# A change to a kernel

A Trainium2 kernel in Tile for eight cores. Each change is traced through the code before it is run; then its result is given, and at the end why.

## The inputs

From the reference program:

~~~python
D_MODEL = 1024
BATCH = 1
SEQ = 1024
DEPTH = 1
GDN_HEADS = 4
GDN_HEAD_DIM = 128
GDN_WIDTH = GDN_HEADS * GDN_HEAD_DIM
GDN_CONV = 4
GDN_CHUNK = 64
NSA_Q_HEADS = 8
NSA_KV_HEADS = 2
NSA_HEAD_DIM = 64
NSA_WIDTH = NSA_Q_HEADS * NSA_HEAD_DIM
NSA_KV_WIDTH = NSA_KV_HEADS * NSA_HEAD_DIM
NSA_CMP_LEN = 32
NSA_CMP_STRIDE = 16
NSA_CMP_HIDDEN = 256
NSA_SEL_LEN = 64
NSA_TOPN = 16
NSA_WINDOW = 512
NSA_QBLOCK = 64
NSA_FORCE_SCORE = 1e4
NEG_INF = -1e30
MIX_WIDTH = GDN_WIDTH + NSA_WIDTH
IN_SIZES = (GDN_WIDTH, GDN_WIDTH, GDN_WIDTH, GDN_WIDTH, GDN_HEADS, GDN_HEADS,
            NSA_WIDTH, NSA_KV_WIDTH, NSA_KV_WIDTH, NSA_KV_WIDTH, NSA_KV_WIDTH,
            NSA_KV_WIDTH, NSA_KV_WIDTH, 3 * NSA_Q_HEADS)
IN_WIDTH = 4 * GDN_WIDTH + 2 * GDN_HEADS + NSA_WIDTH + 6 * NSA_KV_WIDTH + 3 * NSA_Q_HEADS
D_FF = 2816
LN_EPS = 1e-5
RMS_EPS = 1e-6
L2_EPS = 1e-6
DN_ALPHA = (2 * DEPTH) ** 0.25
DN_BETA = (8 * DEPTH) ** -0.25
~~~

The reference program's inputs, by name, type and shape, before any split over the cores:

~~~text
x: bfloat16 [1, 1024, 1024]
ln1_g: bfloat16 [1, 1024]
ln1_b: bfloat16 [1, 1024]
ffn1_wg: bfloat16 [1, 1024, 2816]
ffn1_wu: bfloat16 [1, 1024, 2816]
ffn1_wd: bfloat16 [1, 2816, 1024]
w_in: bfloat16 [1, 1024, 3360]
gdn_conv_w: bfloat16 [1, 4, 1536]
gdn_a_log: bfloat16 [1, 4]
gdn_dt_bias: bfloat16 [1, 4]
gdn_norm_w: bfloat16 [1, 128]
nsa_cmp_pos_k: bfloat16 [1, 32, 64]
nsa_cmp_pos_v: bfloat16 [1, 32, 64]
nsa_cmp_k_w1: bfloat16 [1, 2048, 256]
nsa_cmp_k_w2: bfloat16 [1, 256, 64]
nsa_cmp_v_w1: bfloat16 [1, 2048, 256]
nsa_cmp_v_w2: bfloat16 [1, 256, 64]
w_out: bfloat16 [1, 1024, 1024]
ln2_g: bfloat16 [1, 1024]
ln2_b: bfloat16 [1, 1024]
ffn2_wg: bfloat16 [1, 1024, 2816]
ffn2_wu: bfloat16 [1, 1024, 2816]
ffn2_wd: bfloat16 [1, 2816, 1024]
ln3_g: bfloat16 [1, 1024]
ln3_b: bfloat16 [1, 1024]
~~~

## The kernel

This version passes the check below. Parts that the changes do not touch are left out, as marked.

~~~python
import numpy as np
import concourse.bass as bass
from concourse import mybir
from concourse.libnrt import PhysicalAddress, get_dma_mask_from_physical, logical_to_physical_core_id
from concourse.kernels.custom_comms.operand import DstId, remote_transfer
BF = mybir.dt.bfloat16
F32 = mybir.dt.float32
ACT = mybir.ActivationFunctionType
ALU = mybir.AluOpType
AX = mybir.AxisListType
NEG = -1e30
ALPHA = 2.0 ** 0.25
G8 = [list(range(8))]
G2 = [[0, 1], [2, 3], [4, 5], [6, 7]]
def input_shard_spec():
    return {
        "x": (None, ("core_a", "core_b"), None),
        "ffn1_wg": (None, None, "hbm"),
        "ffn1_wu": (None, None, "hbm"),
        "ffn1_wd": (None, "hbm", None),
        "ffn2_wg": (None, None, "hbm"),
        "ffn2_wu": (None, None, "hbm"),
        "ffn2_wd": (None, "hbm", None),
    }
def _consts():
# ... lines 26 to 28 left out
    ident = np.eye(128)
# ... lines 30 to 38 left out
    U = (i[:, None] <= i[None, :]).astype(bf)
# ... lines 40 to 56 left out
def kernel(tc, ins, outs):
# ... lines 58 to 67 left out
    pid_v = nc.vector.partition_id()
    half = pid_sp % 2
    with tc.manual_schedule(engines={mybir.EngineType.SP, mybir.EngineType.PE, mybir.EngineType.DVE, mybir.EngineType.Activation}), tc.sbuf_pool(name="wreg", bufs=1) as wp, tc.sbuf_pool(name="sb", bufs=1) as sb, \
# ... lines 71 to 73 left out
        def place(pool, base, phase, shape, dt, name, bufs=1):
            o = cur.get(phase, base)
            n = int(np.prod(shape[1:])) * mybir.dt.size(dt)
            n = (n + 31) // 32 * 32
            cur[phase] = o + n * bufs
            return lambda: pool.tile(list(shape), dt, name=name, tag=f"{phase}_{name}", offset=o, bufs=bufs)
        def ovt(phase, shape, dt, name):
            return place(ov, 0, f"ov{phase}", shape, dt, name)()
        def bank(name="pb", shape=(128, 512), dt=F32, tag="pb"):
            return pp.tile(list(shape), dt, name=name, tag=tag, bufs=4)
        def nbank(name="pn", shape=(128, 512), dt=F32):
            return bank(name, shape, dt, "pn")
        xo = ovt(1, [128, 2, 1024], BF, "xo")
        nc.sync.dma_start(out=xo[:, 0, :], in_=ins["x"][0, bass.ds(half * 128, 128), :])
        nc.sync.dma_start(out=xo[:, 1, :], in_=ins["x"][0, bass.ds(128 - half * 128, 128), :])
        cb = sb.tile([128, 12 * 128], BF, name="cb")
        nc.scalar.dma_start(out=cb[:, 0:128], in_=cb_d[:, 0:128])
        ident = cb[:, 0:128]
        trim, trimT, wm, wmT = (cb[:, 128 * (1 + k):128 * (2 + k)] for k in range(4))
        def lev(l):
            return cb[:, 128 * (5 + l):128 * (6 + l)]
        FC = [(0, 256), (256, 640), (640, 1024), (1024, 1408)]
        def load_ffn(L, behind=None, between=lambda n: None):
            wg, wu, off = [], [], 0
            for n, (a, b) in enumerate(FC):
                for lst, nm in ((wg, "wg"), (wu, "wu")):
                    t = wp.tile([128, 8, b - a], BF, name=f"{L}{nm}{n}", offset=off)
                    off += 8 * (b - a) * 2
                    dma = nc.sync.dma_start(out=t[:], in_=ins[f"{L}_{nm}"][0, :, a:b].rearrange("(k p) f -> p k f", p=128))
                    if behind is not None and len(wu) == 0 and len(wg) == 0:
                        after(dma, behind)
                    lst.append(t)
                between(n)
            wd = []
            for n, (a, b) in enumerate(((0, 6), (6, 11))):
                t = wp.tile([128, b - a, 1024], BF, name=f"{L}wd{n}", offset=off)
                off += (b - a) * 2048
                nc.sync.dma_start(out=t[:], in_=ins[f"{L}_wd"][0, a * 128:b * 128, :].rearrange("(k p) f -> p k f", p=128))
                wd.append(t)
            return wg, wu, wd
        U = sb.tile([128, 128], BF, name="U")
        mc = sb.tile([128, 64], BF, name="mc")
        mct = sb.tile([64, 128], BF, name="mct")
        cw = place(ov, 22016, "ov_cw", [4, 1536], BF, "cw")()
        lnr = rot.tile([32, 128], BF, name="lnr", bufs=1)
        pos = sb.tile([32, 2, 64], BF, name="pos")
        ga = sb.tile([128, 8], BF, name="ga")
        nw = sb.tile([128, 128], BF, name="nw")
        w2 = sb.tile([128, 2, 2, 64], BF, name="w2c")
        kall = sb.tile([128, 8, 2, 2, 128], BF, name="kall")
        vall = sb.tile([128, 8, 2, 2, 65], BF, name="vall")
        kwin = sb.tile([128, 4, 2, 128], BF, name="kwin")
        for t in (kall[64:128, :, 0], kwin[64:128]):
            nc.gpsimd.memset(t, 0.0)
        def small_loads(n):
# ... lines 129 to 141 left out
            if n == 3:
                dma(out=pos[:, 0, :], in_=ins["nsa_cmp_pos_k"][0, :, :])
                dma(out=pos[:, 1, :], in_=ins["nsa_cmp_pos_v"][0, :, :])
                for kd, s in enumerate("kv"):
                    dma(out=w2[:, kd], in_=ins[f"nsa_cmp_{s}_w2"][0, :, :].rearrange("(t r) d -> r t d", r=128))
                dma(out=kall[64:66, :, 0], in_=krow_d[bass.ds(pid_sp, 1), :, :].rearrange("o r (a c d) -> (o r) a c d", a=8, c=2))
                dma(out=kwin[64:66], in_=wrow_d[bass.ds(pid_sp, 1), :, :].rearrange("o r (a c d) -> (o r) a c d", a=4, c=2))
        W1 = load_ffn("ffn1", between=small_loads)
        R2 = 67584
        off = R2
        CH = [(2056, 3360), (1536, 2056), (512, 1024), (0, 512), (1024, 1536)]
        win = []
        for n, (a, b) in enumerate(CH):
            t = wp.tile([128, 8, b - a], BF, name=f"win{n}", offset=off)
            off += 8 * (b - a) * 2
            win.append(t)
        def load_win(n):
            a, b = CH[n]
            return nc.sync.dma_start(out=win[n][:], in_=ins["w_in"][0, :, a:b].rearrange("(k p) f -> p k f", p=128))
        def wcol(k, a, n):
            for i, (lo, hi) in enumerate(CH):
                if lo <= a and a + n <= hi:
                    return win[i][:, k, a - lo:a - lo + n]
            raise AssertionError
        lnp = {}
        def load_ln(nm):
            for s in ("g", "b"):
                t = sb.tile([128, 1024], BF, name=f"{nm}{s}", tag=f"ln{s}")
                nc.sync.dma_start(out=t[:], in_=ins[f"{nm}_{s}"][0:1, :].partition_broadcast(128))
                lnp[nm, s] = t
        def after(dma, inst):
            tc.add_manual_dep(dma.ins, inst.ins.name, mybir.DependencyInfo(mybir.DependencyClass.Sync, mybir.DependencyReason.DATA), reason="load pacing")
        load_ln("ln1")
        load_win(0)
        load_win(1)
        kown = sb.tile([128, 2, 2, 128], BF, name="kown")
        nc.gpsimd.memset(kown[64:128], 0.0)
        nc.gpsimd.memset(kown[64:66], 1.0)
        nc.gpsimd.memset(kown[64:65], 0.0)
        qT = sb.tile([128, 2, 4, 128], BF, name="qT")
        nc.gpsimd.memset(qT[64:128], 0.0)
        nc.gpsimd.memset(qT[64:65], 1.0)
        kcmp = sb.tile([128, 2, 64], BF, name="kcmp")
# ... lines 185 to 187 left out
        vown = sb.tile([128, 2, 2, 65], BF, name="vown")
        nc.gpsimd.memset(vown[:, :, :, 64:65], 1.0)
        vcmp = sb.tile([64, 2, 65], BF, name="vcmp")
        nc.gpsimd.memset(vcmp[:, :, 64:65], 1.0)
        mhalf = sb.tile([128, 8], F32, name="mhalf")
        nc.gpsimd.memset(mhalf[:], -0.5)
        ones_b = sb.tile([128, 128], BF, name="ones_b")
        nc.gpsimd.memset(ones_b[:], 1.0)
        one_b = sb.tile([128, 1], BF, name="one_b")
        nc.gpsimd.memset(one_b[:], 1.0)
        nm2 = sb.tile([128, 2, 3, 4, 2], BF, name="nm2")
        nc.gpsimd.memset(nm2[:], 1.0)
        def fslice(lst, f):
            for (a, b), t in zip(FC, lst):
                if a <= f * 128 < b:
                    return t, f * 128 - a
        def ffn(W, aT, hT, yo, early, hook=lambda f0: None):
            wg, wu, wd = W
            open_ = {}
            def up(f0, lo, hi):
# ... lines 208 to 215 left out
                if hi == 2:
                    pg, pu = open_.pop(f0)
                    sg = rot.tile([128, 2, 2, 128], BF, name="sg", tag="sg")
# ... lines 219 to 266 left out
        ea = sb.tile([128, 4], F32, name="ea")
        xa = ovt(1, [128, 1024], F32, "xa")
        cwT = sb.tile([128, 48, 1], BF, name="cwT")
        lnT = sb.tile([128, 4, 8], F32, name="lnT")
        dg = [place(wp, 0, "r1_mid", [128, 16, 128], BF, f"dg{i}") for i in range(3)]
        def setup(f0):
            if f0 == 0:
                nc.scalar.activation(ea[:], ga[:, 0:4], ACT.Exp)
            if f0 == 2:
                nc.vector.tensor_scalar(out=xa[:], in0=xo[:, 0, :], scalar1=2.0 * ALPHA, scalar2=None, op0=ALU.mult)
            if f0 == 4:
                pcw = nbank("pcw", (128, 12, 4), BF)
                for c in range(12):
                    nc.tensor.transpose(pcw[:, c, :], cw[:, c * 128:(c + 1) * 128], ident[0:4, 0:4])
                nc.vector.tensor_copy(out=cwT[:, :, 0], in_=pcw[:].rearrange("p a b -> p (a b)"))
                plr = nbank("plr", (128, 32), BF)
                nc.tensor.transpose(plr[:], lnr[:], ident[0:32, 0:32])
                nc.vector.tensor_copy(out=lnT[:].rearrange("p a b -> p (a b)"), in_=plr[:])
            i = {6: 0, 8: 1, 10: 2}.get(f0)
            if i is not None:
                dg[i] = dg[i]()
                nc.vector.tensor_tensor(out=dg[i][:], in0=ident.unsqueeze(1).broadcast_to([128, 16, 128]), in1=cwT[:, 16 * i:16 * i + 16].broadcast_to([128, 16, 128]), op=ALU.mult)
        ym = ffn(W1, lambda k, lo, hi: xT[:, k, lo * 128:hi * 128], hT1, yo, 0, setup)
        p2p(yr[:], lambda me: [(me ^ 1, yo[:], yr[:])])
        eps_of = {"ln1": 4e-5, "ln2": 1e-5, "ln3": 4e-5}
        def norm(y, halves, nm):
            st = rot.tile([128, 2, 6], F32, name="bnst", tag="bnst")
            for n in range(2):
                halves(n)
                nc.vector.bn_stats(out=st[:, n, :], in_=y[:, n * 512:(n + 1) * 512])
            mv = rot.tile([128, 2], F32, name="mv", tag="mv")
            nc.vector.bn_aggr(out=mv[:], in_=st[:])
            rs = rot.tile([128, 2], F32, name="rs", tag="rs")
            nc.vector.tensor_scalar(out=rs[:, 0:1], in0=mv[:, 1:2], scalar1=eps_of[nm], scalar2=None, op0=ALU.add)
            nc.gpsimd.tensor_tensor(out=rs[:, 0:1], in0=rs[:, 0:1], in1=mhalf[:, 0:1], op=ALU.pow)
            nc.vector.scalar_tensor_tensor(out=rs[:, 1:2], in0=mv[:, 0:1], scalar=-1.0, in1=rs[:, 0:1], op0=ALU.mult, op1=ALU.mult)
            xh = rot.tile([128, 1024], BF, name="xh", tag="xh", bufs=1)
            nc.scalar.activation(xh[:, 0:384], y[:, 0:384], ACT.Identity, scale=rs[:, 0:1], bias=rs[:, 1:2])
            nc.vector.tensor_scalar(out=xh[:, 384:1024], in0=y[:, 384:1024], scalar1=mv[:, 0:1], scalar2=rs[:, 0:1], op0=ALU.subtract, op1=ALU.mult)
            return xh
        def affine(xbf, xh, nm):
            nc.vector.tensor_tensor(out=xbf[:], in0=xh[:], in1=lnp[nm, "g"][:], op=ALU.mult)
            nc.vector.tensor_tensor(out=xbf[:], in0=xbf[:], in1=lnp[nm, "b"][:], op=ALU.add)
        def affine_T(dst, xh, i):
            pts = [bank("pt", (128, 4, 128), BF) for _ in range(2)]
            for k in (4, 0, 5, 1, 6, 2, 7, 3):
                nc.tensor.transpose(pts[k // 4][:, k % 4, :], xh[:, k * 128:(k + 1) * 128], ident)
            for k in (4, 0, 5, 1, 6, 2, 7, 3):
                g, b = lnT[:, i, k:k + 1], lnT[:, i + 1, k:k + 1]
                if k < 4:
                    nc.scalar.activation(dst(k), pts[0][:, k, :], ACT.Identity, scale=g, bias=b)
                else:
                    nc.vector.tensor_scalar(out=dst(k), in0=pts[1][:, k - 4, :], scalar1=g, scalar2=b, op0=ALU.mult, op1=ALU.add)
        y1 = ovt(1, [128, 1024], F32, "y1")
        got = nc.vector.tensor_tensor(out=xa[:], in0=xa[:], in1=yr[:], op=ALU.add)
        after(load_win(2), got)
        load_win(3)
        xh = norm(y1, lambda n: nc.vector.tensor_tensor(out=y1[:, n * 512:(n + 1) * 512], in0=ym[n][:], in1=xa[:, n * 512:(n + 1) * 512], op=ALU.add), "ln1")
        hal = ovt(2, [128, 10, 8, 19], BF, "hal")
        nc.vector.memset(hal[:, 0], 0.0)
        nc.vector.memset(hal[:, 9], 0.0)
        kc2 = ovt(2, [128, 2, 3, 144], BF, "kc2")
        x1T = sb.tile([128, 8, 147], BF, name="x1T")
        affine_T(lambda k: x1T[:, k, 3:131], xh, 0)
        hs = sb.tile([128, 8, 19], BF, name="hs")
        nc.vector.tensor_copy(out=hs[:, :, 0:16], in_=x1T[:, :, 3:19])
        nc.vector.tensor_copy(out=hs[:, :, 16:19], in_=x1T[:, :, 128:131])
        def allgather(dsts_srcs):
            with tc.collective(replica_groups=G8, shared_outs=[d for d, _ in dsts_srcs], sems=1) as cc:
                tot = 0
                for d, s in dsts_srcs:
                    tot += cc.remote_dma_broadcast_einops(d, s, remote_sem=cc.sems[0], repeat="R p f -> S p R f")
                cc.wait_inc(cc.sems[0], tot, acquire=[d for d, _ in dsts_srcs])
        allgather([(hal[:, 1:9].rearrange("p r k t -> p r (k t)"), hs[:].rearrange("p k t -> p (k t)"))])
        xown = lambda k: x1T[:, k, 3:131]
# ... lines 342 to 348 left out
        for i, c in enumerate((2952, 3208)):
            for k in range(8):
                nc.tensor.matmul(pv[:, i].rearrange("p a b -> p (a b)"), lhsT=xown(k), rhs=wcol(k, c, 128), start=(k == 0), stop=(k == 7))
        nc.scalar.copy(out=vown[:, :, :, 0:64], in_=pv[:])
        allgather([(kall[0:64].rearrange("p r a b c -> p r (a b c)"), kown[0:64].rearrange("p a b c -> p (a b c)")),
                   (vall[:].rearrange("p r a b c -> p r (a b c)"), vown[:].rearrange("p a b c -> p (a b c)"))])
        pga = bank("pga", (128, 32))
        for i, (c, n) in enumerate(((2048, 8), (3336, 24))):
            for k in range(8):
                nc.tensor.matmul(pga[:, 8 * i:8 * i + n], lhsT=xown(k), rhs=wcol(k, c, n), start=(k == 0), stop=(k == 7))
        pq = nbank("pq", (128, 4, 128))
        for j in range(4):
            for k in range(8):
                nc.tensor.matmul(pq[:, j, :], lhsT=wcol(k, 2056 + j * 128, 128), rhs=xown(k), start=(k == 0), stop=(k == 7))
        tt = sb.tile([128, 32], F32, name="tt")
        nc.vector.tensor_scalar(out=tt[:], in0=pga[:], scalar1=-1.0, scalar2=None, op0=ALU.mult)
        nc.vector.tensor_tensor(out=tt[:, 4:8], in0=pga[:, 4:8], in1=ga[:, 4:8], op=ALU.add)
        sp = sb.tile([128, 32], F32, name="sp")
        nc.scalar.activation(sp[:], tt[:], ACT.Softplus)
        qv = qT[0:64].rearrange("p v (j h) t -> p (v j) h t", h=2)
        nc.scalar.mul(out=qv[:, :, 0, :], in_=pq[0:64], mul=0.125)
        g = sb.tile([128, 4], F32, name="g")
        nc.vector.scalar_tensor_tensor(out=g[:], in0=sp[:, 4:8], scalar=-1.0, in1=ea[:], op0=ALU.mult, op1=ALU.mult)
        def split3(x, n, name):
            t = sb.tile([128, 3, n], BF, name=name)
            r = sb.tile([128, n], F32, name=name + "r")
            nc.vector.tensor_copy(out=t[:, 0], in_=x)
            for i in (1, 2):
                nc.vector.tensor_tensor(out=r[:], in0=(x if i == 1 else r[:]), in1=t[:, i - 1], op=ALU.subtract)
                nc.vector.tensor_copy(out=t[:, i], in_=r[:])
            return t
        g3 = split3(g[:], 4, "g3")
        ar = sb.tile([128, 5, 4], F32, name="ar")
        nc.vector.tensor_scalar(out=ar[:, 0], in0=sp[:, 0:4], scalar1=-1.0, scalar2=None, op0=ALU.mult)
        def cumulate():
            pgc = bank("pgc", (128, 2, 4))
            for r, w in enumerate((U, ones_b)):
                for i in range(3):
                    nc.tensor.matmul(pgc[:, r, :], lhsT=w[:], rhs=g3[:, i], start=(i == 0), stop=(i == 2))
            nc.vector.tensor_copy(out=ar[:, 3:5], in_=pgc[:])
            nc.vector.tensor_tensor(out=ar[:, 1], in0=ar[:, 0], in1=ar[:, 3], op=ALU.add)
            nc.vector.tensor_tensor(out=ar[:, 2], in0=ar[:, 4], in1=ar[:, 3], op=ALU.subtract)
            nc.vector.tensor_scalar(out=ngc[:], in0=ar[:, 3], scalar1=-1.0, scalar2=None, op0=ALU.mult)
            v8 = sb.tile([128, 2, 4], F32, name="v8")
            nc.vector.tensor_copy(out=v8[:, 0], in_=ar[:, 1])
            nc.vector.tensor_copy(out=v8[:, 1], in_=ar[:, 3])
            return split3(v8[:].rearrange("p a b -> p (a b)"), 8, "v3")
        ngc = sb.tile([128, 4], F32, name="ngc")
        zs = sb.tile([128, 4, 128], BF, name="zs")
        def project_z():
            pz = bank("pz")
            for k in range(8):
                nc.tensor.matmul(pz[:], lhsT=xown(k), rhs=wcol(k, 1536, 512), start=(k == 0), stop=(k == 7))
            nc.scalar.activation(zs[:].rearrange("p h d -> p (h d)"), pz[:], ACT.Silu)
            nc.vector.tensor_tensor(out=zs[:], in0=zs[:], in1=nw[:].unsqueeze(1).broadcast_to([128, 4, 128]), op=ALU.mult)
        mid = lambda shape, dt, name, bufs=1: place(wp, 0, "r1_mid", shape, dt, name, bufs=bufs)
        t3 = lambda shape, dt, name: place(ov, 8192, "ov3", shape, dt, name)()
        w1 = mid([128, 2, 16, 256], BF, "w1c")()
        cv = mid([128, 12, 128], BF, "cv")()
        raw = ovt(2, [128, 12, 131], BF, "raw")
        nc.vector.tensor_scalar(out=qv[:, :, 1, :], in0=pq[64:128], scalar1=0.125, scalar2=None, op0=ALU.mult)
        got = nc.vector.tensor_copy(out=x1T[:, :, 0:3], in_=hal[:, bass.ds(pid_v, 1), :, 16:19].rearrange("p o k t -> p (o k) t"))
        nc.vector.tensor_copy(out=x1T[:, :, 131:147], in_=hal[:, bass.ds(pid_v + 2, 1), :, 0:16].rearrange("p o k t -> p (o k) t"))
        after(load_win(4), got)
        def project(i):
            for c0, m in ((4 * i, 3), (4 * i + 3, 1)):
                pr = bank("pr", (128, 3, 131))
                for j in range(m):
                    for k in range(8):
                        nc.tensor.matmul(pr[:, j, :], lhsT=wcol(k, (c0 + j) * 128, 128), rhs=x1T[:, k, 0:131], start=(k == 0), stop=(k == 7))
                if m == 3:
                    nc.vector.tensor_copy(out=raw[:, c0:c0 + m, :], in_=pr[:, 0:m])
                else:
                    nc.scalar.copy(out=raw[:, c0:c0 + m, :], in_=pr[:, 0:m])
        def conv(i):
            pcv = bank("pcv", (128, 4, 128))
            for j in range(4):
                for t in range(4):
                    nc.tensor.matmul(pcv[:, j, :], lhsT=dg[i][:, 4 * j + t, :], rhs=raw[:, 4 * i + j, t:t + 128], start=(t == 0), stop=(t == 3))
            nc.scalar.activation(cv[:, 4 * i:4 * i + 4, :], pcv[:], ACT.Silu)
        sq = t3([128, 2, 4, 128], BF, "sq")
        rn = sb.tile([128, 2, 4], F32, name="rn")
        def norms(i, src):
            nc.vector.tensor_tensor(out=sq[:, i], in0=src, in1=src, op=ALU.mult)
            pss = bank("pss", (128, 4))
            for h in range(4):
                nc.tensor.matmul(pss[:, h:h + 1], lhsT=sq[:, i, h, :], rhs=one_b[:], start=True, stop=True)
            nc.vector.tensor_scalar(out=rn[:, i], in0=pss[:], scalar1=1e-6, scalar2=None, op0=ALU.add)
            nc.gpsimd.tensor_tensor(out=rn[:, i], in0=rn[:, i], in1=mhalf[:, 0:4], op=ALU.pow)
        HP = (slice(0, 2), slice(2, 4))
        ib = ident.unsqueeze(1).broadcast_to([128, 4, 128])
        cp = (lambda out, in_: nc.vector.tensor_copy(out=out, in_=in_), lambda out, in_: nc.scalar.copy(out=out, in_=in_))
        PT = sb.tile([128, 4, 128], BF, name="PT")
        Us = sb.tile([128, 4, 128], BF, name="Us")
        nW = sb.tile([128, 4, 128], BF, name="nW")
        QS = sb.tile([128, 4, 128], BF, name="QS")
        So = sb.tile([128, 4, 128], BF, name="So")
        ogd = sb.tile([128, 4, 128], BF, name="ogd")
        gte = sb.tile([128, 24], F32, name="gte")
        gate = gte[:].rearrange("p (v g b) -> p b v g", v=2, b=3)
        keep = {}
        vwin = sb.tile([128, 4, 2, 65], BF, name="vwin")
        def window():
            for s in range(4):
                keep["win"] = nc.vector.tensor_copy(out=kwin[0:64, s], in_=kall[0:64, bass.ds((pid_v + (4 + s)) % 8, 1), 1].rearrange("p o c d -> p (o c) d"))
                nc.vector.tensor_copy(out=vwin[:, s], in_=vall[:, bass.ds((pid_v + (4 + s)) % 8, 1), 1].rearrange("p o c d -> p (o c) d"))
            for kd, s in enumerate("kv"):
                dma = nc.sync.dma_start(out=w1[:, kd], in_=ins[f"nsa_cmp_{s}_w1"][0, :, :].rearrange("(p r) h -> r p h", r=128))
                if kd == 0:
                    after(dma, keep["win"])
        def gdn():
            qcT, kcT = cv[:, 0:4], cv[:, 4:8]
            project(1)
            v3 = cumulate()
            project(0)
            conv(1)
            norms(1, kcT)
            E = [t3([128, 4, 128], BF, n) for n in ("EL", "EP")]
            EL, EP = E
            pE = [bank("pel", (128, 4, 128)) for _ in range(2)]
            for a in range(2):
                for h in range(4):
                    for i in range(3):
                        nc.tensor.matmul(pE[a][:, h, :], lhsT=v3[:, i, 4 * a + h:4 * a + h + 1].broadcast_to([128, 128]), rhs=ident, start=(i == 0), stop=False)
                    nc.tensor.matmul(pE[a][:, h, :], lhsT=ident, rhs=trimT, start=False, stop=True)
            conv(0)
            project(2)
            window()
            rkb = sb.tile([128, 4], BF, name="rkb")
            nc.vector.tensor_copy(out=rkb[:], in_=rn[:, 1])
            pbc = bank("pbc", (128, 4, 128))
            for h in range(4):
                nc.tensor.matmul(pbc[:, h, :], lhsT=rkb[:, h:h + 1].broadcast_to([128, 128]), rhs=ident, start=True, stop=True)
            knT = t3([128, 4, 128], BF, "knT")
            nc.vector.tensor_tensor(out=knT[:], in0=kcT, in1=pbc[:], op=ALU.mult)
            conv(2)
            pkk = bank("pkk", (128, 4, 128))
            for h in range(4):
                nc.tensor.matmul(pkk[:, h, :], lhsT=knT[:, h, :], rhs=knT[:, h, :], start=True, stop=True)
            project_z()
            for a in range(2):
                for h in range(4):
                    nc.scalar.activation(E[a][:, h, :], pE[a][:, h, :], ACT.Exp, bias=ngc[:, h:h + 1])
            sc = sb.tile([128, 5, 4, 1], F32, name="sc")
            nc.scalar.activation(sc[:].rearrange("p a b o -> p (a b o)"), ar[:].rearrange("p a b -> p (a b)"), ACT.Exp)
            nc.scalar.activation(gte[:], sp[:, 8:32], ACT.Exp, scale=-1.0)
            norms(0, qcT)
            LT = t3([128, 4, 128], BF, "LT")
            nc.vector.tensor_tensor(out=LT[:], in0=pkk[:], in1=EL[:], op=ALU.mult)
            nB = []
            for l in range(7):
                t = t3([128, 4, 128], BF, f"nB{l}")
                eng = nc.vector if l < 3 else nc.gpsimd
                eng.tensor_tensor(out=t[:], in0=LT[:], in1=lev(l).unsqueeze(1).broadcast_to([128, 4, 128]), op=ALU.mult)
                if l == 0:
# ... lines 504 to 506 left out
            XT = [nB[0][:, HP[a]] for a in range(2)]
            X = []
            for a in range(2):
                px = bank("px", (128, 2, 128), BF)
                for h in range(2):
                    nc.tensor.transpose(px[:, h, :], XT[a][:, h, :], ident)
                x = mk["X"][a]()
                cp[a](x[:], px[:])
                X.append(x)
            for i in (1, 2):
                nc.vector.tensor_tensor(out=sc[:, i, :, 0], in0=sc[:, i, :, 0], in1=rn[:, 1], op=ALU.mult)
            yield 1
            rhsT = mid([128, 4, 256], BF, "rhsT")()
            kd_ = mid([128, 4, 128], BF, "kd")()
            qe = mid([128, 4, 128], BF, "qe")()
            glI = mid([128, 4, 128], BF, "glI")()
            b4 = lambda i: sc[:, i].broadcast_to([128, 4, 128])
            def side(l):
                if l == 2:
                    pm = nbank("pm", (128, 4, 128))
                    for h in range(4):
                        nc.tensor.matmul(pm[:, h, :], lhsT=knT[:, h, :], rhs=qcT[:, h, :], start=True, stop=True)
                    nc.vector.tensor_tensor(out=PT[:], in0=pm[:], in1=EP[:], op=ALU.mult)
                if l in (3, 4, 5):
                    c0 = {3: 8, 4: 4, 5: 0}[l]
                    pn = nbank("pn", (128, 4, 128), BF)
                    for h in range(4):
                        nc.tensor.transpose(pn[:, h, :], cv[:, c0 + h, :], ident)
                    if l == 3:
                        nc.vector.tensor_tensor(out=rhsT[:, :, 0:128], in0=pn[:], in1=b4(0), op=ALU.mult)
                        nc.vector.tensor_tensor(out=glI[:], in0=ib, in1=b4(4), op=ALU.mult)
                    elif l == 4:
                        nc.vector.tensor_tensor(out=rhsT[:, :, 128:256], in0=pn[:], in1=b4(1), op=ALU.mult)
                        nc.vector.tensor_tensor(out=kd_[:], in0=pn[:], in1=b4(2), op=ALU.mult)
                    else:
                        nc.vector.tensor_tensor(out=qe[:], in0=pn[:], in1=b4(3), op=ALU.mult)
            for l in range(1, 7):
                Z = []
                for a in range(2):
                    pz_ = bank("pZ", (128, 2, 128))
                    nc.tensor.matmul(pz_[:], lhsT=ident, rhs=ib[:, 0:2], start=True, stop=True)
                    for h in range(2):
                        nc.tensor.matmul(pz_[:, h, :], lhsT=nB[l][:, 2 * a + h, :], rhs=X[a][:, h, :], start=False, stop=True, skip_group_check=True)
                    z = mk["Z"][a]()
                    cp[1](z[:], pz_[:])
                    Z.append(z)
                side(l)
                yield 1
                nX, nXT = [], []
                for a in range(2):
                    if l < 6:
                        pxx = bank("pxx", (128, 2, 128))
                        for h in range(2):
                            nc.tensor.matmul(pxx[:, h, :], lhsT=XT[a][:, h, :], rhs=Z[a][:, h, :], start=True, stop=True)
                        x = mk["X"][a]()
                        cp[1](x[:], pxx[:])
                        nX.append(x)
                    pxt = bank("pxt", (128, 2, 128))
                    for h in range(2):
                        nc.tensor.matmul(pxt[:, h, :], lhsT=Z[a][:, h, :], rhs=XT[a][:, h, :], start=True, stop=True)
                    xt = mk["XT"][a]()
                    cp[1 if l < 6 else a](xt[:], pxt[:])
                    nXT.append(xt)
                X, XT = nX, nXT
                yield 1
            MB = [mid([128, 2, 2, 128], BF, f"MB{a}")() for a in range(2)]
            mball = [place(wp, R2 + 29184, "r2_m", [128, 8, 2, 2, 128], BF, f"mball{a}")() for a in range(2)]
            for a in range(2):
                puw = bank("puw", (128, 2, 2, 128))
                for h in range(2):
                    nc.tensor.matmul(puw[:, h].rearrange("p a b -> p (a b)"), lhsT=XT[a][:, h, :], rhs=rhsT[:, 2 * a + h, :], start=True, stop=True)
                nc.scalar.mul(out=nW[:, HP[a]], in_=puw[:, :, 1], mul=-1.0)
                nc.vector.tensor_copy(out=Us[:, HP[a]], in_=puw[:, :, 0])
# ... lines 580 to 619 left out
            rq = sb.tile([128, 4], F32, name="rq")
            nc.vector.tensor_scalar(out=rq[:], in0=rn[:, 0], scalar1=float(128.0 ** -0.5), scalar2=None, op0=ALU.mult)
            osq = rot.tile([128, 4, 128], BF, name="osq", tag="osq", bufs=1)
            oss = sb.tile([128, 4], F32, name="oss")
# ... lines 624 to 626 left out
            orr = sb.tile([128, 4, 1], F32, name="orr")
# ... lines 628 to 632 left out
        onsa = sb.tile([128, 8, 64], BF, name="onsa")
        def branch_tiles(br, kv):
            if br == 1:
                return [(kown[:, 0, kv, :], vown[:, 0, kv, :], trim, trimT, 128)] + \
                       [(kall[:, j, 0, kv, :], vall[:, j, 0, kv, :], None, None, 128) for j in range(7)]
            if br == 2:
                return [(kown[:, 1, kv, :], vown[:, 1, kv, :], trim, trimT, 128)] + \
                       [(kwin[:, s, kv, :], vwin[:, s, kv, :], wm if s == 0 else None, wmT if s == 0 else None, 128) for s in range(4)]
            return [(kcmp[:, kv, :], vcmp[:, kv, :], mc[:], mct[:], 64)]
        mx = sb.tile([128, 2, 4, 2, 8], F32, name="mx")
        mm = sb.tile([128, 2, 3, 4], F32, name="mm")
        x1 = sb.tile([128, 1024], BF, name="x1", tag="x1")
# ... lines 645 to 659 left out
        def maxima_cmp(kv):
            pS = nbank("pSc", (128, 4, 64))
            for gq in range(4):
                nc.tensor.matmul(pS[:, gq, :], lhsT=qT[:, kv, gq, :], rhs=kcmp[:, kv, :], start=True, stop=False)
                nc.tensor.matmul(pS[:, gq, :], lhsT=ident, rhs=mc[:], start=False, stop=True)
            nc.vector.tensor_reduce(out=mm[:, kv, 0], in_=pS[:], axis=AX.X, op=ALU.max)
            nc.vector.tensor_scalar(out=nm2[:, kv, 0, :, 1], in0=mm[:, kv, 0], scalar1=-1e29, scalar2=-1.0, op0=ALU.max, op1=ALU.mult)
        mkpe = place(wp, R2 + 16384, "r2_pe", [128, 4, 128], BF, "pe", bufs=4)
        obs = {}
        def prep(br, kv):
            pr_ = nbank("pmr", (128, 4, 128))
            for gq in range(4):
                nc.tensor.matmul(pr_[64:66, gq, :], lhsT=nm2[:, kv, br, gq, :], rhs=ident, start=True, stop=True)
            qa = rot.tile([128, 4, 128], BF, name="qa", tag="qa")
            nc.vector.tensor_copy(out=qa[:], in_=qT[:, kv])
            nc.scalar.copy(out=qa[64:66], in_=pr_[64:66])
            return qa
        def finish(br, kv, po):
            cf = rot.tile([128, 4, 1], F32, name="cf", tag="cf")
            nc.vector.tensor_scalar(out=cf[:, :, 0], in0=po[:, :, 64], scalar1=1e-30, scalar2=None, op0=ALU.max)
            nc.vector.reciprocal(out=cf[:], in_=cf[:])
            nc.vector.tensor_tensor(out=cf[:, :, 0], in0=cf[:, :, 0], in1=gate[:, br, kv], op=ALU.mult)
            ob = rot.tile([128, 4, 64], F32, name="ob", tag="ob", bufs=3)
            nc.vector.tensor_tensor(out=ob[:], in0=po[:, :, 0:64], in1=cf[:].broadcast_to([128, 4, 64]), op=ALU.mult)
            if kv in obs:
                last = len(obs[kv][1]) == 2
                dst = onsa[:, 4 * kv:4 * kv + 4, :] if last else ob[:]
                nc.vector.tensor_tensor(out=dst, in0=obs[kv][0][:], in1=ob[:], op=ALU.add)
            obs[kv] = (ob, obs.get(kv, (None, []))[1] + [br])
        def attend(order):
            steps = [(o, i) for o in order for i in range(len(branch_tiles(*o)))]
            D = 2
# ... lines 692 to 718 left out
        def nsa():
# ... lines 720 to 725 left out
            for kd in range(2):
                nc.tensor.transpose(ppos[:, kd, :], pos[:, kd, :], ident[0:32, 0:32])
            for kd in range(2):
                for par in range(2):
                    nc.vector.tensor_copy(out=kc2[par * 64:(par + 1) * 64, kd, 2, 0:32].rearrange("p (a b) -> p a b", b=2)[:, :, 0], in_=ppos[:, kd, :].rearrange("p (a b) -> p a b", b=2)[:, :, par])
            for kv in range(2):
                nc.vector.tensor_copy(out=kc2[0:64, :, kv, :], in_=pc[kv * 64:(kv + 1) * 64, :, :])
                nc.scalar.copy(out=kc2[64:128, :, kv, 0:143], in_=pc[kv * 64:(kv + 1) * 64, :, 1:144])
            wo = place(wp, R2, "r2_wo", [128, 8, 1024], BF, "wo")()
            keep["wo"] = wo
            nc.sync.dma_start(out=wo[:], in_=ins["w_out"][0, :, :].rearrange("(k p) f -> p k f", p=128))
            yield
            m0 = maxima(0, 2)
            for _ in range(4):
# ... lines 740 to 751 left out
            pcol = sb.tile([128, 4, 1], F32, name="pcol")
            nc.vector.tensor_copy(out=pcol[:], in_=ph[:, :, 16:17])
            hx = sb.tile([128, 4, 16], F32, name="hx")
            nc.vector.tensor_tensor(out=hx[:], in0=ph[:, :, 0:16], in1=pcol[:].broadcast_to([128, 4, 16]), op=ALU.add)
            h2 = sb.tile([128, 4, 16], F32, name="h2")
# ... lines 757 to 760 left out
            h3 = sb.tile([128, 4, 16], F32, name="h3")
# ... lines 762 to 765 left out
            hg = sb.tile([128, 4, 16], BF, name="hg")
# ... lines 767 to 771 left out
            cown = sb.tile([64, 2, 16], BF, name="cown")
            nc.vector.tensor_copy(out=cown[:], in_=pcm[:])
            call = sb.tile([64, 8, 2, 2, 8], BF, name="call")
# ... lines 775 to 786 left out
            vcT = sb.tile([64, 2, 64], BF, name="vcT")
# ... lines 788 to 797 left out
        other = nsa()
# ... lines 799 to 801 left out
        for _ in other:
# ... lines 803 to 806 left out
        mixT = sb.tile([128, 8, 128], BF, name="mixT", tag="mixT")
# ... lines 808 to 812 left out
        nc.scalar.copy(out=mixT[:, 4:8], in_=pmx[:, 4:8])
        nc.vector.tensor_copy(out=mixT[:, 0:4], in_=pmx[:, 0:4])
        y2 = ovt(4, [128, 1024], F32, "y2")
        pw = [nbank("pwo") for _ in range(2)]
        for n in range(2):
            for i, k in enumerate((4, 5, 6, 7, 0, 1, 2, 3)):
                nc.tensor.matmul(pw[n][:], lhsT=mixT[:, k, :], rhs=wo[:, k, n * 512:(n + 1) * 512], start=(i == 0), stop=(i == 7))
        xh2 = norm(y2, lambda n: nc.vector.scalar_tensor_tensor(out=y2[:, n * 512:(n + 1) * 512], in0=x1[:, n * 512:(n + 1) * 512], scalar=ALPHA, in1=pw[n][:], op0=ALU.mult, op1=ALU.add), "ln2")
        x2T = ovt(4, [128, 2, 8, 128], BF, "x2T")
        affine_T(lambda k: x2T[:, 0, k, :], xh2, 2)
        p2p(x2T[:, 1], lambda me: [(me ^ 1, x2T[:, 0], x2T[:, 1])])
        x2 = sb.tile([128, 8, 128], BF, name="x2", tag="mixT").rearrange("p a b -> p (a b)")
        affine(x2, xh2, "ln2")
        load_ln("ln3")
        hT2 = ovt(4, [128, 11, 256], BF, "hT2")
        yo2 = ovt(4, [128, 1024], BF, "yo2")
# ... lines 829 to 836 left out
        x3 = sb.tile([128, 1024], BF, name="x3", tag="x1")
# ... lines 838 to 842 left out
~~~

## The check

Each version is built for the chip and then run in the instruction-level simulator with its race detector on. The run must end, and the outputs must be finite and agree with the reference within bounds. A version can fail by a data race, a semaphore race, a deadlock, NaN or inf, wrong values, a read of memory that it has not written, or a refusal by the build. The simulator fills memory that was never written with NaN and refuses most reads of bytes that still belong to an earlier tile. Tile gives a tile its slot at its first write; tiles of one tag take their slots in the order in which the code first writes them, while other ready work may be reordered; a deadlock over slots is found when the kernel is built. The race detector takes semaphore waits and drains, with what follows from them, as order. Queue order serves between TensorE's matmuls and transposes, except in the row-tile case below; on another engine it does not order a compute instruction's write after an earlier compute instruction's read, whatever the distance. It also counts as data races, when nothing orders them, two engines on one PSUM bank and 32-partition quadrant, reads included; two matmuls from different row tiles of one tiling mode into one bank and quadrant; and two Pool instructions in which different Q7 cores both read or both write the same 16 partitions, the cores being counted from each operand's start partition. A wait on an engine's compute instruction covers its earlier compute instructions. Most reads of SBUF or PSUM bytes last written under another tensor's name are refused, padding included.

## Change 1, to the kernel above

~~~diff
--- before.py
+++ after.py
@@ -149,7 +149,7 @@
         W1 = load_ffn("ffn1", between=small_loads)
         R2 = 67584
         off = R2
-        CH = [(2056, 3360), (1536, 2056), (512, 1024), (0, 512), (1024, 1536)]
+        CH = [(2056, 2824), (2824, 3360), (1536, 2048), (512, 1024), (0, 512), (1024, 1536)]
         win = []
         for n, (a, b) in enumerate(CH):
             t = wp.tile([128, 8, b - a], BF, name=f"win{n}", offset=off)
@@ -171,8 +171,8 @@
                 lnp[nm, s] = t
         def after(dma, inst):
             tc.add_manual_dep(dma.ins, inst.ins.name, mybir.DependencyInfo(mybir.DependencyClass.Sync, mybir.DependencyReason.DATA), reason="load pacing")
-        load_ln("ln1")
-        load_win(0)
+        wba = sb.tile([128, 8, 8], BF, name="wba")
+        nc.sync.dma_start(out=wba[:], in_=ins["w_in"][0, :, 2048:2056].rearrange("(k p) f -> p k f", p=128))
         load_win(1)
         kown = sb.tile([128, 2, 2, 128], BF, name="kown")
         nc.gpsimd.memset(kown[64:128], 0.0)
@@ -278,7 +278,7 @@
                 pcw = nbank("pcw", (128, 12, 4), BF)
                 for c in range(12):
                     nc.tensor.transpose(pcw[:, c, :], cw[:, c * 128:(c + 1) * 128], ident[0:4, 0:4])
-                nc.vector.tensor_copy(out=cwT[:, :, 0], in_=pcw[:].rearrange("p a b -> p (a b)"))
+                nc.vector.tensor_scalar(out=cwT[:, :, 0], in0=pcw[:].rearrange("p a b -> p (a b)"), scalar1=0.5, scalar2=None, op0=ALU.mult)
                 plr = nbank("plr", (128, 32), BF)
                 nc.tensor.transpose(plr[:], lnr[:], ident[0:32, 0:32])
                 nc.vector.tensor_copy(out=lnT[:].rearrange("p a b -> p (a b)"), in_=plr[:])
@@ -319,8 +319,9 @@
                     nc.vector.tensor_scalar(out=dst(k), in0=pts[1][:, k - 4, :], scalar1=g, scalar2=b, op0=ALU.mult, op1=ALU.add)
         y1 = ovt(1, [128, 1024], F32, "y1")
         got = nc.vector.tensor_tensor(out=xa[:], in0=xa[:], in1=yr[:], op=ALU.add)
-        after(load_win(2), got)
-        load_win(3)
+        after(load_win(3), got)
+        load_win(0)
+        load_win(4)
         xh = norm(y1, lambda n: nc.vector.tensor_tensor(out=y1[:, n * 512:(n + 1) * 512], in0=ym[n][:], in1=xa[:, n * 512:(n + 1) * 512], op=ALU.add), "ln1")
         hal = ovt(2, [128, 10, 8, 19], BF, "hal")
         nc.vector.memset(hal[:, 0], 0.0)
@@ -355,18 +356,35 @@
         pga = bank("pga", (128, 32))
         for i, (c, n) in enumerate(((2048, 8), (3336, 24))):
             for k in range(8):
-                nc.tensor.matmul(pga[:, 8 * i:8 * i + n], lhsT=xown(k), rhs=wcol(k, c, n), start=(k == 0), stop=(k == 7))
-        pq = nbank("pq", (128, 4, 128))
-        for j in range(4):
-            for k in range(8):
-                nc.tensor.matmul(pq[:, j, :], lhsT=wcol(k, 2056 + j * 128, 128), rhs=xown(k), start=(k == 0), stop=(k == 7))
+                nc.tensor.matmul(pga[:, 8 * i:8 * i + n], lhsT=xown(k), rhs=wba[:, k, :] if i == 0 else wcol(k, c, n), start=(k == 0), stop=(k == 7))
+        raw = ovt(2, [128, 12, 131], BF, "raw")
+        got = nc.vector.tensor_copy(out=x1T[:, :, 0:3], in_=hal[:, bass.ds(pid_v, 1), :, 16:19].rearrange("p o k t -> p (o k) t"))
+        nc.vector.tensor_copy(out=x1T[:, :, 131:147], in_=hal[:, bass.ds(pid_v + 2, 1), :, 0:16].rearrange("p o k t -> p (o k) t"))
+        after(load_win(5), got)
+        load_win(2)
+        def project(i):
+            for c0, m in ((4 * i, 3), (4 * i + 3, 1)):
+                pr = bank("pr", (128, 3, 131))
+                for j in range(m):
+                    for k in range(8):
+                        nc.tensor.matmul(pr[:, j, :], lhsT=wcol(k, (c0 + j) * 128, 128), rhs=x1T[:, k, 0:131], start=(k == 0), stop=(k == 7))
+                if m == 3:
+                    nc.vector.tensor_copy(out=raw[:, c0:c0 + m, :], in_=pr[:, 0:m])
+                else:
+                    nc.scalar.copy(out=raw[:, c0:c0 + m, :], in_=pr[:, 0:m])
         tt = sb.tile([128, 32], F32, name="tt")
         nc.vector.tensor_scalar(out=tt[:], in0=pga[:], scalar1=-1.0, scalar2=None, op0=ALU.mult)
         nc.vector.tensor_tensor(out=tt[:, 4:8], in0=pga[:, 4:8], in1=ga[:, 4:8], op=ALU.add)
         sp = sb.tile([128, 32], F32, name="sp")
         nc.scalar.activation(sp[:], tt[:], ACT.Softplus)
-        qv = qT[0:64].rearrange("p v (j h) t -> p (v j) h t", h=2)
-        nc.scalar.mul(out=qv[:, :, 0, :], in_=pq[0:64], mul=0.125)
+        tiny = sb.tile([128, 1], F32, name="tiny")
+        table = lambda f: nc.scalar.activation(tiny[:], mhalf[:, 0:1], f)
+        table(ACT.Tanh)
+        project(1)
+        pq = nbank("pq", (128, 4, 128))
+        for j in range(4):
+            for k in range(8):
+                nc.tensor.matmul(pq[:, j, :], lhsT=wcol(k, 2056 + j * 128, 128), rhs=xown(k), start=(k == 0), stop=(k == 7))
         g = sb.tile([128, 4], F32, name="g")
         nc.vector.scalar_tensor_tensor(out=g[:], in0=sp[:, 4:8], scalar=-1.0, in1=ea[:], op0=ALU.mult, op1=ALU.mult)
         def split3(x, n, name):
@@ -380,52 +398,43 @@
         g3 = split3(g[:], 4, "g3")
         ar = sb.tile([128, 5, 4], F32, name="ar")
         nc.vector.tensor_scalar(out=ar[:, 0], in0=sp[:, 0:4], scalar1=-1.0, scalar2=None, op0=ALU.mult)
-        def cumulate():
-            pgc = bank("pgc", (128, 2, 4))
-            for r, w in enumerate((U, ones_b)):
-                for i in range(3):
-                    nc.tensor.matmul(pgc[:, r, :], lhsT=w[:], rhs=g3[:, i], start=(i == 0), stop=(i == 2))
-            nc.vector.tensor_copy(out=ar[:, 3:5], in_=pgc[:])
-            nc.vector.tensor_tensor(out=ar[:, 1], in0=ar[:, 0], in1=ar[:, 3], op=ALU.add)
-            nc.vector.tensor_tensor(out=ar[:, 2], in0=ar[:, 4], in1=ar[:, 3], op=ALU.subtract)
-            nc.vector.tensor_scalar(out=ngc[:], in0=ar[:, 3], scalar1=-1.0, scalar2=None, op0=ALU.mult)
-            v8 = sb.tile([128, 2, 4], F32, name="v8")
-            nc.vector.tensor_copy(out=v8[:, 0], in_=ar[:, 1])
-            nc.vector.tensor_copy(out=v8[:, 1], in_=ar[:, 3])
-            return split3(v8[:].rearrange("p a b -> p (a b)"), 8, "v3")
         ngc = sb.tile([128, 4], F32, name="ngc")
+        pgc = bank("pgc", (128, 2, 4))
+        for r, w in enumerate((U, ones_b)):
+            for i in range(3):
+                nc.tensor.matmul(pgc[:, r, :], lhsT=w[:], rhs=g3[:, i], start=(i == 0), stop=(i == 2))
+        nc.vector.tensor_copy(out=ar[:, 2:4], in_=pgc[:])
+        nc.vector.tensor_tensor(out=ar[:, 1], in0=ar[:, 0], in1=ar[:, 2], op=ALU.add)
+        nc.vector.tensor_scalar(out=ngc[:], in0=ar[:, 2], scalar1=-1.0, scalar2=None, op0=ALU.mult)
+        v3 = split3(ar[:, 1:3].rearrange("p a b -> p (a b)"), 8, "v3")
+        nc.vector.tensor_tensor(out=ar[:, 4], in0=ar[:, 3], in1=ar[:, 2], op=ALU.subtract)
+        qv = qT[0:64].rearrange("p v (j h) t -> p (v j) h t", h=2)
+        for h in range(2):
+            nc.scalar.mul(out=qv[:, :, h, :], in_=pq[h * 64:(h + 1) * 64], mul=0.125)
         zs = sb.tile([128, 4, 128], BF, name="zs")
+        def silu2(out, u):
+            th = rot.tile([128, 512], F32, name="th", tag="th", bufs=1)
+            nc.scalar.activation(th[:], u, ACT.Tanh)
+            nc.vector.scalar_tensor_tensor(out=out, in0=th[:], scalar=1.0, in1=u, op0=ALU.add, op1=ALU.mult)
         def project_z():
-            pz = bank("pz")
+            pz = nbank("pz")
             for k in range(8):
                 nc.tensor.matmul(pz[:], lhsT=xown(k), rhs=wcol(k, 1536, 512), start=(k == 0), stop=(k == 7))
-            nc.scalar.activation(zs[:].rearrange("p h d -> p (h d)"), pz[:], ACT.Silu)
-            nc.vector.tensor_tensor(out=zs[:], in0=zs[:], in1=nw[:].unsqueeze(1).broadcast_to([128, 4, 128]), op=ALU.mult)
+            th = rot.tile([128, 512], F32, name="thz", tag="th", bufs=1)
+            nc.scalar.activation(th[:], pz[:], ACT.Tanh, scale=0.5)
+            fz = zs[:].rearrange("p h d -> p (h d)")
+            nc.vector.scalar_tensor_tensor(out=fz, in0=th[:], scalar=1.0, in1=pz[:], op0=ALU.add, op1=ALU.mult)
+            nc.vector.scalar_tensor_tensor(out=zs[:], in0=zs[:], scalar=0.5, in1=nw[:].unsqueeze(1).broadcast_to([128, 4, 128]), op0=ALU.mult, op1=ALU.mult)
         mid = lambda shape, dt, name, bufs=1: place(wp, 0, "r1_mid", shape, dt, name, bufs=bufs)
         t3 = lambda shape, dt, name: place(ov, 8192, "ov3", shape, dt, name)()
         w1 = mid([128, 2, 16, 256], BF, "w1c")()
         cv = mid([128, 12, 128], BF, "cv")()
-        raw = ovt(2, [128, 12, 131], BF, "raw")
-        nc.vector.tensor_scalar(out=qv[:, :, 1, :], in0=pq[64:128], scalar1=0.125, scalar2=None, op0=ALU.mult)
-        got = nc.vector.tensor_copy(out=x1T[:, :, 0:3], in_=hal[:, bass.ds(pid_v, 1), :, 16:19].rearrange("p o k t -> p (o k) t"))
-        nc.vector.tensor_copy(out=x1T[:, :, 131:147], in_=hal[:, bass.ds(pid_v + 2, 1), :, 0:16].rearrange("p o k t -> p (o k) t"))
-        after(load_win(4), got)
-        def project(i):
-            for c0, m in ((4 * i, 3), (4 * i + 3, 1)):
-                pr = bank("pr", (128, 3, 131))
-                for j in range(m):
-                    for k in range(8):
-                        nc.tensor.matmul(pr[:, j, :], lhsT=wcol(k, (c0 + j) * 128, 128), rhs=x1T[:, k, 0:131], start=(k == 0), stop=(k == 7))
-                if m == 3:
-                    nc.vector.tensor_copy(out=raw[:, c0:c0 + m, :], in_=pr[:, 0:m])
-                else:
-                    nc.scalar.copy(out=raw[:, c0:c0 + m, :], in_=pr[:, 0:m])
         def conv(i):
             pcv = bank("pcv", (128, 4, 128))
             for j in range(4):
                 for t in range(4):
                     nc.tensor.matmul(pcv[:, j, :], lhsT=dg[i][:, 4 * j + t, :], rhs=raw[:, 4 * i + j, t:t + 128], start=(t == 0), stop=(t == 3))
-            nc.scalar.activation(cv[:, 4 * i:4 * i + 4, :], pcv[:], ACT.Silu)
+            silu2(cv[:, 4 * i:4 * i + 4, :].rearrange("p a b -> p (a b)"), pcv[:].rearrange("p a b -> p (a b)"))
         sq = t3([128, 2, 4, 128], BF, "sq")
         rn = sb.tile([128, 2, 4], F32, name="rn")
         def norms(i, src):
@@ -454,45 +463,37 @@
                 nc.vector.tensor_copy(out=vwin[:, s], in_=vall[:, bass.ds((pid_v + (4 + s)) % 8, 1), 1].rearrange("p o c d -> p (o c) d"))
             for kd, s in enumerate("kv"):
                 dma = nc.sync.dma_start(out=w1[:, kd], in_=ins[f"nsa_cmp_{s}_w1"][0, :, :].rearrange("(p r) h -> r p h", r=128))
-                if kd == 0:
-                    after(dma, keep["win"])
         def gdn():
             qcT, kcT = cv[:, 0:4], cv[:, 4:8]
-            project(1)
-            v3 = cumulate()
+            conv(1)
             project(0)
-            conv(1)
             norms(1, kcT)
+            rkb = sb.tile([128, 4], BF, name="rkb")
+            nc.vector.tensor_copy(out=rkb[:], in_=rn[:, 1])
             E = [t3([128, 4, 128], BF, n) for n in ("EL", "EP")]
             EL, EP = E
-            pE = [bank("pel", (128, 4, 128)) for _ in range(2)]
-            for a in range(2):
+            def decay(a):
+                pE = bank("pE", (128, 4, 128))
                 for h in range(4):
                     for i in range(3):
-                        nc.tensor.matmul(pE[a][:, h, :], lhsT=v3[:, i, 4 * a + h:4 * a + h + 1].broadcast_to([128, 128]), rhs=ident, start=(i == 0), stop=False)
-                    nc.tensor.matmul(pE[a][:, h, :], lhsT=ident, rhs=trimT, start=False, stop=True)
-            conv(0)
-            project(2)
-            window()
-            rkb = sb.tile([128, 4], BF, name="rkb")
-            nc.vector.tensor_copy(out=rkb[:], in_=rn[:, 1])
+                        nc.tensor.matmul(pE[:, h, :], lhsT=v3[:, i, 4 * a + h:4 * a + h + 1].broadcast_to([128, 128]), rhs=ident, start=(i == 0), stop=False)
+                    nc.tensor.matmul(pE[:, h, :], lhsT=ident, rhs=trimT, start=False, stop=True)
+                for h in range(4):
+                    nc.scalar.activation(E[a][:, h, :], pE[:, h, :], ACT.Exp, bias=ngc[:, h:h + 1])
+            decay(0)
             pbc = bank("pbc", (128, 4, 128))
             for h in range(4):
                 nc.tensor.matmul(pbc[:, h, :], lhsT=rkb[:, h:h + 1].broadcast_to([128, 128]), rhs=ident, start=True, stop=True)
             knT = t3([128, 4, 128], BF, "knT")
             nc.vector.tensor_tensor(out=knT[:], in0=kcT, in1=pbc[:], op=ALU.mult)
-            conv(2)
+            conv(0)
             pkk = bank("pkk", (128, 4, 128))
             for h in range(4):
                 nc.tensor.matmul(pkk[:, h, :], lhsT=knT[:, h, :], rhs=knT[:, h, :], start=True, stop=True)
-            project_z()
-            for a in range(2):
-                for h in range(4):
-                    nc.scalar.activation(E[a][:, h, :], pE[a][:, h, :], ACT.Exp, bias=ngc[:, h:h + 1])
+            project(2)
             sc = sb.tile([128, 5, 4, 1], F32, name="sc")
             nc.scalar.activation(sc[:].rearrange("p a b o -> p (a b o)"), ar[:].rearrange("p a b -> p (a b)"), ACT.Exp)
             nc.scalar.activation(gte[:], sp[:, 8:32], ACT.Exp, scale=-1.0)
-            norms(0, qcT)
             LT = t3([128, 4, 128], BF, "LT")
             nc.vector.tensor_tensor(out=LT[:], in0=pkk[:], in1=EL[:], op=ALU.mult)
             nB = []
@@ -513,8 +514,9 @@
                 x = mk["X"][a]()
                 cp[a](x[:], px[:])
                 X.append(x)
-            for i in (1, 2):
+            for i in (1, 4):
                 nc.vector.tensor_tensor(out=sc[:, i, :, 0], in0=sc[:, i, :, 0], in1=rn[:, 1], op=ALU.mult)
+            window()
             yield 1
             rhsT = mid([128, 4, 256], BF, "rhsT")()
             kd_ = mid([128, 4, 128], BF, "kd")()
@@ -522,7 +524,12 @@
             glI = mid([128, 4, 128], BF, "glI")()
             b4 = lambda i: sc[:, i].broadcast_to([128, 4, 128])
             def side(l):
+                if l == 1:
+                    conv(2)
+                    decay(1)
+                    norms(0, qcT)
                 if l == 2:
+                    project_z()
                     pm = nbank("pm", (128, 4, 128))
                     for h in range(4):
                         nc.tensor.matmul(pm[:, h, :], lhsT=knT[:, h, :], rhs=qcT[:, h, :], start=True, stop=True)
@@ -534,12 +541,12 @@
                         nc.tensor.transpose(pn[:, h, :], cv[:, c0 + h, :], ident)
                     if l == 3:
                         nc.vector.tensor_tensor(out=rhsT[:, :, 0:128], in0=pn[:], in1=b4(0), op=ALU.mult)
-                        nc.vector.tensor_tensor(out=glI[:], in0=ib, in1=b4(4), op=ALU.mult)
+                        nc.vector.tensor_tensor(out=glI[:], in0=ib, in1=b4(3), op=ALU.mult)
                     elif l == 4:
                         nc.vector.tensor_tensor(out=rhsT[:, :, 128:256], in0=pn[:], in1=b4(1), op=ALU.mult)
-                        nc.vector.tensor_tensor(out=kd_[:], in0=pn[:], in1=b4(2), op=ALU.mult)
+                        nc.vector.tensor_tensor(out=kd_[:], in0=pn[:], in1=b4(4), op=ALU.mult)
                     else:
-                        nc.vector.tensor_tensor(out=qe[:], in0=pn[:], in1=b4(3), op=ALU.mult)
+                        nc.vector.tensor_tensor(out=qe[:], in0=pn[:], in1=b4(2), op=ALU.mult)
             for l in range(1, 7):
                 Z = []
                 for a in range(2):
@@ -550,8 +557,6 @@
                     z = mk["Z"][a]()
                     cp[1](z[:], pz_[:])
                     Z.append(z)
-                side(l)
-                yield 1
                 nX, nXT = [], []
                 for a in range(2):
                     if l < 6:
@@ -568,7 +573,8 @@
                     cp[1 if l < 6 else a](xt[:], pxt[:])
                     nXT.append(xt)
                 X, XT = nX, nXT
-                yield 1
+                side(l)
+                yield 2
             MB = [mid([128, 2, 2, 128], BF, f"MB{a}")() for a in range(2)]
             mball = [place(wp, R2 + 29184, "r2_m", [128, 8, 2, 2, 128], BF, f"mball{a}")() for a in range(2)]
             for a in range(2):
@@ -731,6 +737,7 @@
             for kv in range(2):
                 nc.vector.tensor_copy(out=kc2[0:64, :, kv, :], in_=pc[kv * 64:(kv + 1) * 64, :, :])
                 nc.scalar.copy(out=kc2[64:128, :, kv, 0:143], in_=pc[kv * 64:(kv + 1) * 64, :, 1:144])
+            load_ln("ln1")
             wo = place(wp, R2, "r2_wo", [128, 8, 1024], BF, "wo")()
             keep["wo"] = wo
             nc.sync.dma_start(out=wo[:], in_=ins["w_out"][0, :, :].rearrange("(k p) f -> p k f", p=128))
@@ -817,6 +824,7 @@
         for n in range(2):
             for i, k in enumerate((4, 5, 6, 7, 0, 1, 2, 3)):
                 nc.tensor.matmul(pw[n][:], lhsT=mixT[:, k, :], rhs=wo[:, k, n * 512:(n + 1) * 512], start=(i == 0), stop=(i == 7))
+        table(ACT.Silu)
         xh2 = norm(y2, lambda n: nc.vector.scalar_tensor_tensor(out=y2[:, n * 512:(n + 1) * 512], in0=x1[:, n * 512:(n + 1) * 512], scalar=ALPHA, in1=pw[n][:], op0=ALU.mult, op1=ALU.add), "ln2")
         x2T = ovt(4, [128, 2, 8, 128], BF, "x2T")
         affine_T(lambda k: x2T[:, 0, k, :], xh2, 2)
~~~

### Trace

1. Hunks in order.
 - CH: six column ranges instead of five, new offsets in `wp`.
 - `load_ln("ln1")` and the early `load_win(0)` go; `wba` [128,8,8] BF is loaded in `sb`.
 - `cwT` is scaled by 0.5 on its way out of PSUM.
 - Load order becomes win3, win0, win4, later win5, win2.
 - `pga` reads `wba`; halo copies, `raw` and `project` move up; `project(1)` runs before `pq`; `tiny` and `table` are new.
 - `cumulate` is inlined and the rows of `ar` are renumbered.
 - Both `qv` writes are on ScalarE; `silu2` uses `th` (rot, bufs=1); `pz` moves from tag pb to pn.
 - `window` loses its pacing edge and moves.
 - `gdn` is reordered: `decay(a)`; `conv(2)`, `decay(1)`, `norms(0)` in `side(1)`; `project_z` in `side(2)`; one `yield 2` per level.
 - `load_ln("ln1")` enters `nsa`; `table(ACT.Silu)` precedes `norm`.

2. Column cover. Widths are 768, 536, 512, 512, 512, 512. Columns 2048–2056 are in no window. Does any `wcol` raise? The first `pga` pair (2048, 8) now takes `wba[:, k, :]`; in the conditional expression `wcol` is evaluated only for i == 1, (3336, 24), ending at 3360 in win1. `pv` uses 2952 and 3208, both in win1. `pq` reads 2056..2568 in win0. z reads 1536..2048, win2 exactly. Projections 1, 0, 2 read win3, win4, win5. The K columns by IN_SIZES are 2824 and 3080 (win1), and the compression columns 2568 and 2696 end at 2824 (win0). Every 128-column group fits one window; lines 342–348 and 720–725 are left out, but those group boundaries coincide with the cuts.

3. Placement. R2 = 67584. win0 is 12288 B to 79872; win1 8576 to 88448; win2 8192 to 96640; win3 to 104832; win4 to 113024; win5 to 121216. The old end was 121344, so `wp` does not grow. `wo` covers 67584..83968 (win0, win1); `pe` covers 83968..88064 (win1); `mball` covers 96768..113152 (win3 to win5). win2 now lives until `side(2)`: does a printed tile enter 88448..96640 first? `pe` stops at 88064 and `mball` starts at 96768, so win2 is untouched. `wo` is written after the code's reads of win1 (`pga`, `pv`) and of win0 (`pq`, and `pc` ahead of it in `nsa`). `mball` comes after the level loop, hence after `project(2)`.

4. SP queue. Order: `wba`, win1, then win3 waiting on `got` (the xa addition), win0, win4, then win5 waiting on the halo copy, win2, w1, ln1, `wo`. Could a wait depend on something behind it? The halo copy needs `hal`, whose gather needs `x1T`, which needs FFN1 and the small loads, all ahead. `pv` needs win1, ahead. `pq` needs win0 and `project(1)` win3, neither behind win5's wait. w1 waits on the release of FFN1 weights, finished by then. No cycle. The deleted edge from `keep["win"]` was pacing; w1's own data edge to its readers remains with Tile.

5. `wba` layout: partition p, block k, column f holds row 128k+p, the layout of `win`. As `rhs` it is [128,8] BF, into `pga[:, 0:8]`. Written before use, under its own name.

6. Decay arithmetic. `pgc` goes to `ar[:, 2:4]`: row 2 is the cumulative sum, row 3 the total. Row 1 = row 0 + row 2, `ngc` = −row 2, row 4 = row 3 − row 2. `v3` splits rows 1..2, the same eight numbers that `v8` held. After Exp: `b4(3)` total for `glI`, `b4(4)` for `kd_`, `b4(2)` for `qe`, and the `rn` product is on rows 1 and 4. All old indices (4→3, 2→4, 3→2) are mapped in the printed code. Row 4 is written before `sc` reads all of `ar`. Lines 580–619 and 624–632 are left out and could use `sc`.

7. SiLU. With halved taps, PSUM holds u = x/2; (tanh u + 1)·u = x/2·(1+tanh(x/2)) = silu(x). The factor 0.5 is exact in BF, and `cwT` feeds only `dg` in print. z: tanh(0.5·pz), (th+1)·pz, then ·0.5·nw gives silu(z)·nw. Is the operand set legal? The PSUM page of the Trainium skill allows one PSUM tensor input per VectorE instruction; `th` is SBUF, `u` or `pz` the only PSUM one. Both engines read that bank, yet the VectorE instruction needs `th` from the ScalarE one, so the bank reads are ordered. `th` with one buffer is reused only after its VectorE reader, which precedes the next `tanh` in code.

8. `qv`: h=0 reads partitions 0..63 of `pq`, h=1 reads 64..127, both [64,4,128] into partitions 0..63. ScalarE only, so `pq` is not shared between two engines. The rows 64 and up of `qT` come from Pool memsets, disjoint.

9. Halo and `raw`. `raw` sits after `hal` (3040) and `kc2` (1728), at 4768..7936, in phase ov2 in the same order as before; ov3 starts at 8192. `conv(2)` now reads `raw` and `dg[2]` after the first `nsa` step. Is something written over them first? Printed ov3 tiles begin at 8192; `kc2` has its own bytes; the r1_mid tiles follow `dg` in one growing cursor. `mk` is defined in lines left out; nothing printed places it on `raw`. y2 and ov4 come much later.

10. Data order inside `gdn`. `conv(1)` after the early `project(1)`; `norms(1)`, `rkb`, `pbc`, `knT`; `conv(0)`; `pkk`; `LT` needs E[0], from `decay(0)`. `side(1)`: `conv(2)` uses `raw` from `project(2)`; `decay(1)` fills EP; `norms(0)` uses `conv(0)`. `side(2)` reads EP and qcT; `side(3)` transposes cv 8..11, ready. Outside `norms`, `rn[:, 0]` is read only at `rq`. Every read follows its writer.

11. PSUM slots. Tag pb: `pga` is consumed by `tt` before `project(1)`; two `pr`, then `pgc`, `pcv`, two `pr`, `pss`, `pE`, `pbc`, `pcv`, `pkk`, two `pr`, `px`. The longest-held is `pkk`: two `pr` follow it, then `LT` reads it before `px`. At most three are open. The old pair `pel` held two for longer. `side` now follows the `pxx`/`pxt` copies, so none of those is open when `pcv`, `pE`, `pss` come. Tag pn: `pq` is read before anything else takes pn; `pz` is fully read before `pm` is written. How many pn tiles `nsa` holds across a yield is left out; `pz` adds no simultaneous one over `pm`.

12. Yields. Two `yield 1` per level become one `yield 2`. The driver is left out. If it advances `nsa` by the value, counts match; if by one, `for _ in other` drains the rest. `window()` precedes the first yield, so `kwin`, `vwin` and `w1` are written before `nsa` can start inside that loop.

13. ln1. `lnp["ln1", ...]` is now filled within `nsa` after `kc2`. A `affine(..., "ln1")` reached earlier would raise a KeyError at trace time. That call is in left-out lines; it is not decided in print. Tags `lng`/`lnb` are still first written by ln1 provided ln2 loads after it.

14. `tiny` is written by `table` from `mhalf` (memset) and read by nobody; both writers are on ScalarE with a Tile edge. Space: +2048 B `th`, +128 B `wba`, +32 B `tiny`, less `v8`; the full total cannot be formed, and growth is about 2 KiB.

15. Weighing. No printed line breaks. The riskiest new access is `project_z` reading win2 as late as `side(2)`; it closes on `R2 + 29184` = 96768 lying above 96640 and `pe` ending at 88064. Left-out risks are the place of the ln1 affine, hidden uses of `sc`, and pn tiles held in `nsa`. The forecast is a pass.

Verdict before the run: it passes the check (chance of passing: 80 in 100).

### Result

The version passed the check.

## Why change 1 passed

A near version read memory that it had not written, or went out of bounds:

~~~text
concourse.bass_interp.WorkerFailure: Worker process crashed during simulation: 1 (exit code 1), 2 (exit code 1), 3 (exit code 1), 4 (exit code 1), 6 (exit code 1)
Worker 1 raised RuntimeError: Attempt to read data for sbuf tensor win2_174 (id: 32) accessed memory that's uninitialized
(The other workers' errors are in this exception's `raised`, and on stderr.)
~~~

From that version to this one:

~~~diff
--- before.py
+++ after.py
@@ -150,5 +150,5 @@
         R2 = 67584
         off = R2
-        CH = [(2056, 2824), (2824, 3360), (1536, 2056), (512, 1024), (0, 512), (1024, 1536)]
+        CH = [(2056, 2824), (2824, 3360), (1536, 2048), (512, 1024), (0, 512), (1024, 1536)]
         win = []
         for n, (a, b) in enumerate(CH):
@@ -172,4 +172,6 @@
         def after(dma, inst):
             tc.add_manual_dep(dma.ins, inst.ins.name, mybir.DependencyInfo(mybir.DependencyClass.Sync, mybir.DependencyReason.DATA), reason="load pacing")
+        wba = sb.tile([128, 8, 8], BF, name="wba")
+        nc.sync.dma_start(out=wba[:], in_=ins["w_in"][0, :, 2048:2056].rearrange("(k p) f -> p k f", p=128))
         load_win(1)
         kown = sb.tile([128, 2, 2, 128], BF, name="kown")
@@ -355,5 +357,5 @@
         for i, (c, n) in enumerate(((2048, 8), (3336, 24))):
             for k in range(8):
-                nc.tensor.matmul(pga[:, 8 * i:8 * i + n], lhsT=xown(k), rhs=wcol(k, c, n), start=(k == 0), stop=(k == 7))
+                nc.tensor.matmul(pga[:, 8 * i:8 * i + n], lhsT=xown(k), rhs=wba[:, k, :] if i == 0 else wcol(k, c, n), start=(k == 0), stop=(k == 7))
         raw = ovt(2, [128, 12, 131], BF, "raw")
         got = nc.vector.tensor_copy(out=x1T[:, :, 0:3], in_=hal[:, bass.ds(pid_v, 1), :, 16:19].rearrange("p o k t -> p (o k) t"))
~~~

The change is safest to doubt where it delays a weight load past an earlier reader. `load_win(2)` now stands after the `pga` matmuls and after `load_win(5)`. Tile takes dependencies from the accesses as the code writes them, so a read written ahead of the only load of a tile has no write to wait for. The 2048..2056 columns that `pga` needs are therefore held in `wba`, loaded ahead of `load_win(1)` and read as `wba[:, k, :] if i == 0 else wcol(k, c, n)`. `win2` keeps 1536..2048 and is first read in `project_z`, after its load.

The near version had `(1536, 2056)` and `wcol(k, c, n)` for both pairs. Its first `pga` pair (2048, 8) thus read `win2` before `load_win(2)`. The message names `win2_174` as uninitialized, which fits that read; it names no instruction, but the differing lines take only the first `pga` pair off `win2`, and the version without that read passed. The deciding rule comes from the check and the message: most reads of memory never written are refused, this one among them. In the kernel before the change `load_win(1)` filled the tile with 1536..2056 well ahead of `pga`.

On a chip. No chip run of this version is shown, and a pass in the simulator leaves that open.

The trace in hindsight. The forecast was right. Steps 2 and 5 decided it: `pga` no longer asks `wcol` for 2048..2056, and `wba` is written before use. Step 15 ranked the late end of `win2` (96640 against 96768) as the riskiest access; the near run shows that the early end mattered more: a read ahead of the delayed load. Step 5 closed that for `wba` in one clause, without saying that `win2` itself was still unloaded at `pga`. Steps 6, 9, 11, 12 and 13 rested partly on left-out lines: other uses of `sc`, the place of `mk`, pn tiles in `nsa`, the driver and the ln1 affine. The pass settles those doubts for the simulator.

To carry over. When a change moves a tile's load later in the code, list every reader of each column range in that tile and check that none is written ahead of the new load.
